# A change to a kernel

A Trainium2 kernel in raw Bass. Each change is traced through the code before it is run; then its result is given, and at the end why.

## The inputs

From the reference program:

~~~python
D_MODEL = 1024
BATCH = 1
SEQ = 512
DEPTH = 1
D_POOL = D_MODEL // 2
POOL_WINDOWS = (2, 4, 8, 16)
POOL_GROUP = D_POOL // len(POOL_WINDOWS)
D_GLA_V = D_MODEL // 2
GLA_HEADS = 4
GLA_DK = (D_GLA_V // 2) // GLA_HEADS
GLA_DV = D_GLA_V // GLA_HEADS
GLA_RANK = 16
GATE_NORM = 16.0
GLA_CHUNK = 64
D_IN = D_POOL + 2 * GLA_HEADS * GLA_DK + 2 * D_GLA_V + 2 * GLA_RANK
N_EXPERTS = 32
N_GROUPS = 4
EXPERTS_PER_GROUP = N_EXPERTS // N_GROUPS
TOP_K = 2
D_FF = 512
MOE_BLOCK = 512
EPS = 1e-6
kernel_name = "hybrid_pool_gla_groupmoe_adaln_encoder"
_drawn_inputs = setup_inputs
def setup_inputs(seed: int = 0) -> dict:
    key = jax.random.key(seed)
    ks = jax.random.split(key, 20)
    f32 = jnp.float32
    nrm = lambda k, shape, scale: jax.random.normal(k, shape, f32) * scale
    L, D = DEPTH, D_MODEL
    return {
        "x": nrm(ks[0], (BATCH, SEQ, D), 1.0),
        "c": nrm(ks[1], (BATCH, D), 1.0),
        "w_mod": nrm(ks[2], (L, D, 6 * D), 0.5 * D ** -0.5),
        "b_mod": nrm(ks[3], (L, 6 * D), 0.02),
        "w_in": nrm(ks[4], (L, D, D_IN), D ** -0.5),
        "w_pool": nrm(ks[5], (L, len(POOL_WINDOWS), POOL_GROUP, POOL_GROUP), POOL_GROUP ** -0.5),
        "pool_scale": 1.0 + nrm(ks[6], (L, D_POOL), 0.02),
        "w_gk_up": nrm(ks[7], (L, 2, GLA_RANK, GLA_HEADS * GLA_DK), GLA_RANK ** -0.5),
        "b_gk": nrm(ks[8], (L, 2, GLA_HEADS * GLA_DK), 0.1),
        "gla_norm_g": 1.0 + nrm(ks[9], (L, GLA_DV), 0.02),
        "w_out": nrm(ks[10], (L, D, D), D ** -0.5),
        "w_router": nrm(ks[11], (D, N_EXPERTS), D ** -0.5),
        "b_router": nrm(ks[12], (N_EXPERTS,), 0.01),
        "w1": nrm(ks[13], (L, N_EXPERTS, D, D_FF), D ** -0.5),
        "w3": nrm(ks[14], (L, N_EXPERTS, D, D_FF), D ** -0.5),
        "w2": nrm(ks[15], (L, N_EXPERTS, D_FF, D), D_FF ** -0.5),
        "final_g": 1.0 + nrm(ks[16], (D,), 0.02),
    }
def setup_inputs(seed=0):
    import zlib
    import numpy as np
    out = dict(_drawn_inputs(seed))
    spreads = {}
    factors = {'pool_scale': 5.452, 'b_gk': 4.255, 'gla_norm_g': 4.331, 'final_g': 2.869}
    for name, (base, spread) in spreads.items():
        noise = np.random.default_rng([zlib.crc32(name.encode()), seed]).standard_normal(out[name].shape)
        drawn = base * np.exp(spread * noise) if base else spread * noise
        out[name] = __import__('jax').numpy.asarray(drawn.astype(out[name].dtype))
    for name, factor in factors.items():
        out[name] = (out[name] * factor).astype(out[name].dtype)
    return out
~~~

## The kernel

This version passes the check below. Parts that the changes do not touch are left out, as marked.

~~~python
from contextlib import ExitStack
import numpy as np
import concourse.bass as bass
# ... lines 4 to 9 stand in the diff
AX_X = mybir.AxisListType.X
P = 128
D = 1024
S = 512
KD = D // P
NT = S // P
DG = 512
WINDOWS = (2, 4, 8, 16)
HEADS, DK, DV = 4, 64, 128
# ... lines 19 to 22 left out
E_N, G_N, EPG = 32, 4, 8
# ... lines 24 to 29 left out
UNIT = 4096
SLOTS = 8
# ... lines 32 to 37 left out
EXTRA_AHEAD = EXTRA_STEPS - EXTRA_UP + 1
A_AHEAD = Y_AHEAD = 2
SC = dict(c=(0, 8), bmod=(8, 24), pscale=(24, 28), bgk=(28, 32), ng=(32, 33), eps=(33, 34))
# ... lines 41 to 48 stand in the diff
    out, at, ed = [], 0, 0
    for w in WINDOWS:
        out.append((at, w // 2, ed))
        at += S + w - 1
# ... lines 53 to 55 left out
def constants():
    r = np.arange(P)
    cp = np.zeros((P, CP_N), np.float32)
    cp[:, 0:128] = np.eye(P)
    cp[:, 128:192] = np.arange(CAP)[None]
    cp[:, 192:200] = -CAP * np.arange(ROUNDS)[None]
    ct = np.zeros((P, CT_N), np.float32)
    ct[:, 0:512] = (np.arange(S) % CHUNK != 0)[None]
# ... lines 64 to 69 stand in the diff
    cm[:, 128:256] = same & (r[:, None] > r[None, :])
    ce = np.zeros((P, EDGE_N), np.float32)
    t = np.arange(S)
    for w, (_, _, ed) in zip(WINDOWS, POOL_AT):
        cnt = np.minimum(t - w // 2 + w - 1, S - 1) - np.maximum(t - w // 2, 0) + 1
# ... lines 75 to 79 left out
JOBS = ([f"mr{i}" for i in range(4)] + ["mcol"] + [f"xT{k}" for k in range(KD)]
        + [f"u{i}" for i in range(4)] + ["r", "q0", "q1", "k0", "k1"] + [f"gk{i}" for i in range(4)]
        + [f"v{i}" for i in range(4)] + [f"yp{i}" for i in range(4)] + [f"g{i}" for i in range(4)]
        + [f"m{a}{i + j}" for i in (4, 6) for a in "rb" for j in range(2)]
        + [f"att{d}{h}" for d in range(2) for h in range(HEADS)]
        + [f"kdt{d}{p}" for d in range(2) for p in range(2)]
# ... lines 86 to 92 stand in the diff
assert len(JOB) == len(JOBS)
STREAM = (["m0", "m1", "m2", "m3", "u", "qk", "v", "g"] + [f"m{i}" for i in range(4, 12)] + ["wo0", "wo1"])
SU = {n: i for i, n in enumerate(STREAM)}
PRE_UNITS = len(STREAM)
SPLIT = ["u", "qk", "v", "g", "wo0", "wo1"]
DEPTH = 4
LAST_JOB = ["u3", "k1", "v3", "g3", "wo03", "wo13"]
OUT_SCALAR = ([f"mr{i}" for i in range(4)] + [f"xT{k}" for k in range(KD)]
              + [f"u{i}" for i in range(4)] + ["r", "q0", "q1", "k0", "k1"] + [f"gk{i}" for i in range(4)]
# ... lines 102 to 113 stand in the diff
def build(nc, A, out, g2_row, x1_row):
    ctx = ExitStack()
    with ctx:
        def sb(name, shape, dt=F32):
            return ctx.enter_context(nc.sbuf_tensor(name, shape, dt))
        def sem(name):
            return ctx.enter_context(nc.semaphore(name))
        first = (nc.sbuf_base + 63) // 64 * 64
        total = SLOTS * UNIT + 4 * UNIT + 3 * D + 960
        def place(name, at, shape, dt=F32):
# ... lines 124 to 130 stand in the diff
        YA = SLOTS * UNIT + 4 * UNIT
        ring = place("ring", 0, [P, SLOTS, UNIT])
        x1 = place("x1", X1, [P, NT, D])
        mid = place("mid", MID, [P, UNIT])
        low = place("low", LOW, [P, UNIT])
# ... lines 136 to 139 left out
        cat_hi = [place("pool_hi", MID + 2048, [P, 4, S], F32R), place("gla_hi", BIG, [P, 4, S], F32R)]
        cat_lo = [place("pool_lo", 5 * UNIT, [P, 4, S], F32R), place("gla_lo", 6 * UNIT, [P, 4, S], F32R)]
# ... lines 142 to 147 left out
        spread = place("spread", YA, [P, 3 * D])
# ... lines 149 to 152 left out
        extra_rows = place("extra_rows", YA, [P, D])
        y_lo = place("y_lo", YA + D, [P, D], F32R)
        slot_tok = place("slot_tok", YA + 2 * D, [P, 2, S], F32R)
        onehot_t = place("onehot", LOW, [P, NT, P], F32R)
        after = place("after", 4 * UNIT, [P, 2 * UNIT])
# ... lines 158 to 163 stand in the diff
            assert at[0] <= 960
            return keep[:, at[0] - n:at[0]]
        cp = take(CP_N)
        ident, iota, offs = cp[:, 0:128], cp[:, 128:192], cp[:, 192:200]
        cols = take(SC_N)
        col = {n: cols[:, a:b] for n, (a, b) in SC.items()}
        wrt = take(KD * E_N).rearrange("p (k e) -> p k e", k=KD)
# ... lines 171 to 176 left out
        count_i = take(PAIRS).bitcast(I32)
        modc = take(16)
        cs = take(KD)
        ssq = take(NT)
        rstd = take(NT)
# ... lines 182 to 188 stand in the diff
        v_s = scr[:, 2048:4096].rearrange("p (t c) -> p t c", t=NT)
        g_s = scr[:, 4096:6144].rearrange("p (h t) -> p h t", h=HEADS)
        up = scr[:, 4096:4096 + POOL_N]
# ... lines 192 to 202 stand in the diff
        rt_s, rt_sel, rt_a, rt_tmp = (rt[:, i * 128:(i + 1) * 128].rearrange("p (t e) -> p t e", t=NT) for i in range(4))
        rt_srt = rt[:, 512:640].rearrange("p (t g e) -> p t g e", t=NT, g=G_N)
        rt_gs, rt_goh = (rt[:, 640 + i * 16:656 + i * 16].rearrange("p (t g) -> p t g", t=NT) for i in range(2))
        rt_in, rt_oh1, rt_oh2 = (scr[:, 1024 + i * 32:1056 + i * 32].rearrange("p (t e) -> p t e", t=NT) for i in range(3))
# ... lines 207 to 210 left out
        acc = mid[:, :].rearrange("p (t n) -> p t n", t=NT)
# ... lines 212 to 219 left out
        cat = low[:, :].rearrange("p (k t) -> p k t", k=KD)
# ... lines 221 to 225 left out
        h2t = low[:, :].rearrange("p (k t) -> p k t", k=KD)
# ... lines 227 to 234 left out
        bank = [ctx.enter_context(nc.psum_tensor(f"bank{i}", [P, 512], F32)) for i in range(8)]
        def sems(names):
            return [sem(n) for n in names.split()]
        landed = [sem(f"landed{i}") for i in range(SLOTS)]
        x_in = [sem(f"x_in{t}") for t in range(NT)]
        cols_in, ident_in, keep_in, tmp_in, small_in, wr_in, bias_in = sems(
            "cols_in ident_in keep_in tmp_in small_in wr_in bias_in")
        job_done, out_scalar, out_vector = sems("job_done out_scalar out_vector")
        vector_chain, pool_chain = sems("vector_chain pool_chain")
        cs_ready, cb_ready, ssq_ready, std_ready, xn_ready = sems("cs_ready cb_ready ssq_ready std_ready xn_ready")
        h_parts, wr_parts, w_hi_ready, w_lo_ready, chunk_used = sems("h_parts wr_parts w_hi_ready w_lo_ready chunk_used")
        cat_hi_ready, cat_lo_ready, h2_hi_ready, h2_lo_ready, x1_saved = sems(
# ... lines 247 to 254 stand in the diff
        a_done, sil_ready, hid_ready, t_done, hidt_ready = sems(
# ... lines 256 to 261 stand in the diff
        w_mod, w_in, w_out = A["w_mod"][0], A["w_in"][0], A["w_out"][0]
        def rows(w):
            return w.rearrange("(k p) n -> p k n", p=P)
# ... lines 265 to 278 left out
        tail_x = ring[:, s0, :].rearrange("p (t n) -> p t n", t=NT)
        tail_g2, tail_fg = ring[:, s0 + 1, 0:D], ring[:, s0 + 1, D:2 * D]
# ... lines 281 to 294 left out
        def used_up(eng, n):
# ... lines 296 to 300 left out
            else:
                eng.wait_ge(job_done, JOB["mr" + name[1:]] + 1)
        @block.sync
        def _(sp):
# ... lines 305 to 320 left out
            for n in range(SLOTS):
                if n < PRE_SLOTS:
                    used_up(sp, [m for m in range(PRE_UNITS) if m % PRE_SLOTS == n][-1])
                elif n == PRE_SLOTS:
                    sp.wait_ge(job_done, JOB["wo13"] + 1)
                    sp.wait_ge(g2_saved, 16)
                elif n == 6:
                    sp.wait_ge(routed, 1)
                    sp.wait_ge(job_done, len(JOBS))
                    sp.wait_ge(out_vector, len(OUT_VECTOR))
# ... lines 331 to 355 left out
            sp.dma_start(tail_g2, g2_row.to_broadcast([P, D])).then_inc(tail_in, 16)
            sp.dma_start(tail_x, x1_row.rearrange("(t p) n -> p t n", p=P)).then_inc(tail_in, 16)
            sp.dma_start(tail_fg, A["final_g"].rearrange("(a n) -> a n", a=1).to_broadcast([P, D])).then_inc(tail_in, 16)
            out_r = out[0].rearrange("(t p) n -> p t n", p=P)
            for t in range(NT):
                sp.wait_ge(fin, t + 1)
                sp.dma_start(out_r[:, t, :], acc[:, t, :]).then_inc(stored, 16)
            sp.wait_ge(stored, 16 * NT)
        def full(eng, name):
            eng.wait_ge(job_done, JOB[name] + 1)
            return bank[JOB[name] % 8]
        def read_out(eng, name):
            if name in OUT_SCALAR:
# ... lines 369 to 374 stand in the diff
            todo = iter(JOBS)
            def start(name):
                assert next(todo) == name, name
                j = JOB[name]
                if j >= 8:
                    read_out(pe, JOBS[j - 8])
                return bank[j % 8]
# ... lines 382 to 385 left out
            def mod_rows(i):
                b = start(f"mr{i}")
                w = slot_in(f"m{i}")
                for k in range(KD):
                    j = k % 4
                    last = mm(b[32 * j:32 * j + 32, :], cb[:, k, :], w[:, k, :], start=k < 4, stop=k >= 4,
                              tile_position=(0, 32 * j), skip_group_check=True)
                last.then_inc(job_done, 1)
# ... lines 394 to 401 left out
            last.then_inc(job_done, 1)
            for k in range(KD):
# ... lines 404 to 409 left out
                last.then_inc(job_done, 1)
# ... lines 411 to 415 left out
            def low_rank():
# ... lines 417 to 420 left out
                last.then_inc(job_done, 1)
            def product(unit_name, names, a_hi, a_lo, stationary_w, ready=None):
                banks = [start(n) for n in names]
                for k in range(KD):
                    c = KD * SPLIT.index(unit_name) + k
                    pe.wait_ge(w_hi_ready, c + 1)
                    pe.wait_ge(w_lo_ready, c + 1)
                    if ready is not None:
                        ready(k)
                    for i, b in enumerate(banks):
                        s_ = slice(i * P, (i + 1) * P)
                        if stationary_w:
                            last = three(b[:, :], a_hi[:, k, :], a_lo[:, k, :], w_hi[:, c % DEPTH, s_], w_lo[:, c % DEPTH, s_],
                                         k, k == KD - 1, True)
                        else:
                            ah, al = (a_hi[:, k], a_lo[:, k]) if unit_name[0] != "w" else (a_hi[k // 4][:, k % 4], a_lo[k // 4][:, k % 4])
                            last = three(b[:, :], ah[:, s_], al[:, s_], w_hi[:, c % DEPTH, :], w_lo[:, c % DEPTH, :],
                                         k, k == KD - 1, False)
                        if k == KD - 1:
                            last.then_inc(job_done, 1)
                    if k < KD - 1:
                        last.then_inc(chunk_used, 1)
# ... lines 443 to 466 left out
            for d in range(2):
                for pr in range(2):
                    b = [start(f"att{d}{2 * pr + hh}") for hh in range(2)]
                    pe.wait_ge(qe_ready, 2 * d + pr + 1)
                    for t in range(NT):
                        c = slice(t * P, (t + 1) * P)
                        for hh in range(2):
                            r = slice(hh * DK, (hh + 1) * DK)
                            last = mm(b[hh][:, c], ke[r, d, pr, c], qe[r, d, pr, c], start=True, stop=True)
                            if t == NT - 1:
                                last.then_inc(job_done, 1)
            for d in range(2):
                for pr in range(2):
# ... lines 480 to 484 left out
                    last.then_inc(job_done, 1)
            mod_pair(8)
            read_out(pe, "v3")
            for d in range(2):
                for pr in range(2):
                    read_out(pe, f"kdt{d}{pr}")
                    b = [start(f"upd{d}{pr}{par}") for par in range(2)]
                    for t in range(NT):
                        for hh in range(2):
                            for par in range(2):
# ... lines 495 to 499 left out
                                if t == NT - 1 and hh == 1:
                                    last.then_inc(job_done, 1)
            mod_pair(10)
            for pr in range(2):
# ... lines 504 to 506 left out
                for t in range(NT):
# ... lines 508 to 517 left out
                    for n, (d, ch, si) in enumerate(parts):
                        c = slice(ch * CHUNK, (ch + 1) * CHUNK)
                        for hh in range(2):
                            r = slice(hh * DK, (hh + 1) * DK)
# ... lines 522 to 555 stand in the diff
                    pe.wait_ge(h2_ready, t + 1)
                    for j in range(4):
                        k = 4 * hf + j
                        last = nc.tensor.transpose(b[:, j * P:(j + 1) * P], h2[:, t, k * P:(k + 1) * P], ident)
# ... lines 560 to 577 stand in the diff
            A1, A3, TB, Y0, Y1, G0, G1, CA = bank
            SUM_BANKS = (TB, CA, Y0, Y1)
            extra_n = pe.alloc_register("pe_extra_rounds")
# ... lines 581 to 729 left out
        def _(act):
# ... lines 731 to 750 left out
            def high_parts(c0, c1):
                for c in range(c0, c1):
                    n = SU[SPLIT[c // KD]]
                    if SPLIT[c // KD][0] == "w":
                        act.wait_ge(scaled, c - 4 * KD + 1)
                    elif c % KD == 0 or c == c0:
                        act.wait_ge(landed[n % PRE_SLOTS], 16 * (n // PRE_SLOTS + 1))
                    part_free(act, c)
                    nc.scalar.copy(w_hi[:, c % DEPTH, :], raw_chunk(c)).then_inc(w_hi_ready, 1)
            read_out(act, "mcol")
            for k in range(KD):
# ... lines 762 to 764 left out
                a(h_tmp[:, k % 2, :], b[:, :], ACT.Identity, bias=modc[:, k:k + 1], scale=modc[:, 8 + k:9 + k]).then_inc(out_scalar, 1)
# ... lines 766 to 769 left out
            for g in range(4):
                b = full(act, f"u{g}")
                o, left, _ = POOL_AT[g]
                nc.scalar.copy(up[:, o + left:o + left + S], b[:, :]).then_inc(out_scalar, 1)
            b = full(act, "r")
            nc.scalar.copy(r_t, b[0:2 * RANK, :]).then_inc(out_scalar, 1)
            high_parts(12, 20)
            for i, name in enumerate(("q0", "q1", "k0", "k1")):
                b = full(act, name)
                dst = (q_s, q_s, k_s, k_s)[i][:, i % 2, :]
                a(dst, b[:, :], ACT.Copy, scale=DK ** -0.5 if i < 2 else 1.0).then_inc(out_scalar, 1)
            for i in range(4):
                b = full(act, f"gk{i}")
                a(la[:, i // 2, i % 2, :], b[:, :], ACT.Identity, bias=col["bgk"][:, i:i + 1]).then_inc(out_scalar, 1)
# ... lines 784 to 788 left out
            for i in range(4):
                act.wait_ge(gate_exp, i + 1)
                a(bb[:, i // 2, i % 2, :], bb[:, i // 2, i % 2, :], ACT.Ln, bias=1.0).then_inc(softplus, 1)
            high_parts(24, 28)
            for g in range(4):
                b = full(act, f"yp{g}")
                a(cat[:, g, :], b[:, :], ACT.Copy, scale=col["pscale"][:, g:g + 1]).then_inc(out_scalar, 1)
            high_parts(28, 32)
            for h in range(HEADS):
                b = full(act, f"g{h}")
                a(g_s[:, h, :], b[:, :], ACT.Silu).then_inc(out_scalar, 1)
            act.wait_ge(b_ready, 4)
            def decays(i):
                d, pr = i // 2, i % 2
                a(qe[:, d, pr, :], bb[:, d, pr, :], ACT.Exp, scale=1.0 / GATE_NORM).then_inc(exp_ready, 1)
                a(ke[:, d, pr, :], bb[:, d, pr, :], ACT.Exp, scale=-1.0 / GATE_NORM).then_inc(exp_ready, 1)
                whole = bb[:, d, pr, :].rearrange("p (c n) -> p c n", n=CHUNK)[:, :, (CHUNK - 1) if d == 0 else 0]
                a(decay[:, i, :], whole, ACT.Exp, scale=1.0 / GATE_NORM).then_inc(exp_ready, 1)
            def mod_part(i):
                b = full(act, f"mr{i}")
                if i >= 6:
                    act.wait_ge(job_done, JOB[f"mb{i - 2}"] + 1)
# ... lines 811 to 818 stand in the diff
                    act.wait_ge(kd_ready, 4)
                nc.scalar.copy(kdtok[:, i // 2, i % 2, :, :].rearrange("p t c -> p (t c)"), b[:, :]).then_inc(out_scalar, 1)
            for i in range(8, 12):
                mod_part(i)
            def high_cat(k):
                nc.scalar.copy(cat_hi[k // 4][:, k % 4, :], cat[:, k, :]).then_inc(cat_hi_ready, 1)
            read_out(act, "yp3")
            act.wait_ge(job_done, JOB["upd111"] + 1)
            for k in range(4):
                high_cat(k)
            act.wait_ge(job_done, JOB["mb11"] + 1)
            act.wait_ge(g2_saved, 16)
# ... lines 831 to 856 stand in the diff
            A1, A3, TB, Y0, Y1, G0, G1, CA = bank
            extra_n = act.alloc_register("act_extra_rounds")
# ... lines 859 to 868 left out
            def gathered(q, buf, first=False):
# ... lines 870 to 873 left out
                nc.scalar.copy(slot_tok[:, buf, :], CA[:, :]).then_inc(pt_ready, 1)
                if not first:
                    act.wait_ge(yl_ready, 2 * q)
                nc.scalar.copy(w_slot[:, buf:buf + 1], A1[:, 0:1]).then_inc(w_ready, 1)
# ... lines 878 to 888 left out
            def pair(it, j, last_pair=False):
# ... lines 890 to 893 left out
                def extra_round(r):
# ... lines 895 to 900 left out
                    nc.scalar.copy(w_slot[:, nb:nb + 1], A1[:, 0:1]).then_inc(extra, 1)
# ... lines 902 to 907 left out
                    nc.scalar.copy(hid_t.rearrange("p k s -> p (k s)"), TB[:, :]).then_inc(extra, 1)
# ... lines 909 to 916 left out
                if last_pair:
                    act.wait_ge(c_done, 8 * p + 8)
                    for hf in range(2):
                        c = slice(hf * 512, (hf + 1) * 512)
                        act.wait_ge(end_ready, hf + 1)
                        nc.scalar.copy(y_hi[:, c], y_end[:, c]).then_inc(yh_ready, 1)
# ... lines 923 to 934 left out
            for t in range(NT):
                act.wait_ge(acc_done, 8 * PAIRS + 2 * t + 2)
                a(x1[:, t, :], acc[:, t, :], ACT.Square, accum_out=ssq[:, t:t + 1]).then_inc(fin_ssq, 1)
                act.wait_ge(fin_ssq, t + 1)
                a(rstd[:, t:t + 1], ssq[:, t:t + 1], ACT.Sqrt, bias=col["eps"], scale=1.0 / D).then_inc(fin_std, 1)
        @block.vector
        def _(dve):
            v = nc.vector
            n_chain = [0]
            def link(ins):
                n_chain[0] += 1
                ins.then_inc(vector_chain, 1)
                dve.wait_ge(vector_chain, n_chain[0])
            dve.wait_ge(cs_ready, 1)
            v.tensor_copy(cb, cs.unsqueeze(2).to_broadcast([P, KD, 32])).then_inc(cb_ready, 1)
            dve.wait_ge(std_ready, 1)
            link(v.reciprocal(rstd, rstd))
            for t in range(NT):
                v.tensor_scalar(xn[:, t, :], x1[:, t, :], rstd[:, t:t + 1], None, ALU.mult).then_inc(xn_ready, 1)
            b = full(dve, "mcol")
            link(v.tensor_tensor(modc, b[:, 0:16], col["bmod"], ALU.add))
            v.tensor_scalar(modc[:, 8:16], modc[:, 8:16], 1.0, None, ALU.add).then_inc(out_vector, 1)
            def low_weights(c0, c1):
                for c in range(c0, c1):
                    dve.wait_ge(w_hi_ready, c + 1)
                    v.tensor_tensor(w_lo[:, c % DEPTH, :], raw_chunk(c), w_hi[:, c % DEPTH, :].bitcast(F32),
                                    ALU.subtract).then_inc(w_lo_ready, 1)
# ... lines 962 to 972 left out
            low_weights(6, 20)
            for i in range(4):
                read_out(dve, f"gk{i}")
                y, t = la[:, i // 2, i % 2, :], bb[:, i // 2, i % 2, :]
# ... lines 977 to 982 stand in the diff
                link(v.scalar_tensor_tensor(y, y, 0.0, t, ALU.min, ALU.subtract))
                if i // 2 == 0:
                    ins = v.tensor_tensor_scan(t, reset, y, 0.0, ALU.mult, ALU.add)
                else:
                    ins = v.tensor_tensor_scan(t[:, ::-1], reset, y[:, ::-1], 0.0, ALU.mult, ALU.add)
                ins.then_inc(b_ready, 1)
            low_weights(24, 28)
            for t in range(NT):
                b = full(dve, f"v{t}")
                v.tensor_copy(v_s[:, t, :], b[:, :]).then_inc(out_vector, 1)
            low_weights(28, 32)
            read_out(dve, "k1")
            def decayed(i):
                d, pr = i // 2, i % 2
                dve.wait_ge(exp_ready, 3 * i + 3)
                v.tensor_tensor(qe[:, d, pr, :], qe[:, d, pr, :], q_s[:, pr, :], ALU.mult)
                v.tensor_tensor(ke[:, d, pr, :], ke[:, d, pr, :], k_s[:, pr, :], ALU.mult).then_inc(qe_ready, 1)
                dve.wait_ge(qe_ready, i + 1)
                v.tensor_tensor(kd[:, d, pr, :].rearrange("p (c n) -> p c n", n=CHUNK),
                                ke[:, d, pr, :].rearrange("p (c n) -> p c n", n=CHUNK),
                                decay[:, i, :].unsqueeze(2).to_broadcast([P, NCH, CHUNK]), ALU.mult).then_inc(kd_ready, 1)
            def mod_row(i):
                b = full(dve, f"mb{i}")
                c = slice((i % 2) * 512, (i % 2 + 1) * 512)
                bias = bias_b[:, (i - 4) * 512:(i - 3) * 512]
                if i < 10:
                    v.scalar_tensor_tensor((g1b, sh2b, sc2b)[(i - 4) // 2][:, c], b[:, :], 1.0 if i in (8, 9) else 0.0, bias,
# ... lines 1010 to 1022 stand in the diff
                for h in range(HEADS):
                    b = full(dve, f"att{d}{h}")
                    if d:
                        read_out(dve, f"att0{h}")
                    m = masks[:, d * P:(d + 1) * P].bitcast(I32).unsqueeze(1).to_broadcast([P, NT, P])
                    v.copy_predicated(att[:, h, :].rearrange("p (t i) -> p t i", t=NT), m,
                                      b[:, :].rearrange("p (t i) -> p t i", t=NT)).then_inc(out_vector, 1)
            mod_row(8)
            mod_row(9)
            for d in range(2):
                for pr in range(2):
# ... lines 1034 to 1039 left out
                    for i, n in enumerate(order):
# ... lines 1041 to 1043 left out
                        else:
                            s_in = st[d][:, pr, n - 1 if d == 0 else n, :]
                            ins = v.scalar_tensor_tensor(s_out, s_in, decay[:, 2 * d + pr, n:n + 1], upd(n), ALU.mult, ALU.add)
                        if i < NCH - 2:
                            link(ins)
                        else:
                            ins.then_inc(out_vector, 2)
            mod_row(10)
            mod_row(11)
            def low_cat(k):
                dve.wait_ge(cat_hi_ready, k + 1)
                v.tensor_tensor(cat_lo[k // 4][:, k % 4, :], cat[:, k, :], cat_hi[k // 4][:, k % 4, :].bitcast(F32),
                                ALU.subtract).then_inc(cat_lo_ready, 1)
            read_out(dve, "mb11")
# ... lines 1058 to 1075 stand in the diff
                return v.tensor_tensor(x1[:, t, c], x1[:, t, c], b[:, :], ALU.add).then_inc(out_vector, 1)
            for t in range(NT):
                residual(0, t)
            low_weights(44, 48)
            for t in range(NT):
                residual(1, t)
            for t in range(NT):
# ... lines 1083 to 1085 left out
                v.tensor_tensor(h2[:, t, :], h2[:, t, :], sh2b, ALU.add).then_inc(h2_ready, 1)
            dve.wait_ge(keep_in, 48)
            read_out(dve, "lg")
            gview = lambda z: z.rearrange("p t (g e) -> p t g e", g=G_N)
            big4 = [P, NT, G_N, EPG]
# ... lines 1091 to 1107 left out
            goh4 = rt_goh.unsqueeze(3).to_broadcast(big4)
            link(v.tensor_tensor(gview(rt_tmp), gview(rt_sel), goh4, ALU.mult))
            link(v.tensor_reduce(rt_in, gview(rt_tmp).rearrange("p t g e -> p t e g"), AX_X, ALU.add))
            link(v.tensor_tensor(rt_srt, rt_srt, goh4, ALU.mult))
            link(v.tensor_reduce(rt_t12, rt_srt[:, :, :, 0:2].rearrange("p t g e -> p t e g"), AX_X, ALU.add))
# ... lines 1113 to 1120 stand in the diff
            link(v.tensor_tensor(gwt[:, :, 0:E_N], gwt[:, :, 0:E_N], rt_m.unsqueeze(2).to_broadcast([P, NT, E_N]), ALU.mult))
            b = full(dve, "rk")
            v.scalar_tensor_tensor(rankm[:, :, 0:E_N], b[:, 0:NT * E_N].rearrange("p (t e) -> p t e", t=NT), 1.0, rt_a,
                                   ALU.add, ALU.mult).then_inc(out_vector, 1)
            read_out(dve, "rk")
# ... lines 1126 to 1129 left out
            v.tensor_reduce(count_f, b[:, 0:E_N].rearrange("p (a e) -> p a e", e=2), AX_X, ALU.max).then_inc(out_vector, 1)
            read_out(dve, "cnt")
            v.tensor_copy(count_i, count_f).then_inc(routed, 1)
# ... lines 1133 to 1137 left out
            def one_hot(q, off, cols_ready, cols_count):
                v.tensor_scalar(rank_pair, rankm[:, :, bass.ds(2 * q, 2)], off, None, ALU.add).then_inc(cols_ready, 1)
# ... lines 1140 to 1156 left out
            for s_, n_ in ((a_done, A_AHEAD), (y_done, Y_AHEAD), (hid_ready, 1), (hidt_ready, 1), (pt_ready, 1),
                           (yh_ready, 2), (yl_ready, 2), (extra, EXTRA_AHEAD)):
                dve.sem_inc(s_, n_)
            dve.wait_ge(routed, 1)
            dve.wait_ge(job_done, len(JOBS))
            dve.wait_ge(out_scalar, len(OUT_SCALAR))
            dve.sem_inc(moe_init, 1)
            one_hot(0, 0.0, rank_cols, 1).then_inc(p_ready, 1)
            dve.wait_ge(moe_init, 3)
# ... lines 1166 to 1176 stand in the diff
                    dve.wait_ge(y_done, 2 * p + 1 + hf + Y_AHEAD)
                    v.scalar_tensor_tensor(y_end[:, c], (Y0, Y1)[hf][:, :], w_slot[:, j % 2:j % 2 + 1], tail_g2[:, c],
                                           ALU.mult, ALU.mult).then_inc(end_ready, 1)
                for hf in range(2):
# ... lines 1181 to 1186 stand in the diff
                    dve.wait_ge(pt_psum, p + 1)
                    one_hot(p + 1, 0.0, rank_cols, p + 2).then_inc(p_ready, 1)
                add_up(p, range(4))
                dve.wait_ge(a_done, 2 * p + 2 + A_AHEAD)
                dve.wait_ge(sil_ready, p + 1)
                v.tensor_tensor(hid, sil, A3[:, :], ALU.mult).then_inc(hid_ready, 1)
                add_up(p, range(4, 8))
                def extra_round(r):
# ... lines 1195 to 1202 left out
                    v.tensor_tensor(hid_x, sil, A3[:, :], ALU.mult).then_inc(extra, 1)
# ... lines 1204 to 1210 left out
                    if last_pair:
                        ins.then_inc(extra, 1)
                        dve.sem_inc(extra_vector, 1)
# ... lines 1214 to 1225 left out
                for j in range(PPI):
                    pair(it, j)
            for j in range(PPI):
# ... lines 1229 to 1234 stand in the diff
                dve.wait_ge(fin_std, t + 1)
                v.reciprocal(rstd[:, t:t + 1], rstd[:, t:t + 1]).then_inc(fin_rec, 1)
                dve.wait_ge(fin_rec, t + 1)
                v.scalar_tensor_tensor(acc[:, t, :], acc[:, t, :], rstd[:, t:t + 1], tail_fg,
                                       ALU.mult, ALU.mult).then_inc(fin, 1)
        @block.gpsimd
        def _(pool):
            g_ = nc.gpsimd
            n_chain = [0]
            def link(ins):
                n_chain[0] += 1
                ins.then_inc(pool_chain, 1)
                pool.wait_ge(pool_chain, n_chain[0])
            pool.wait_ge(job_done, JOB["mcol"] + 1)
            g_.memset(up, 0.0).then_inc(pads_zero, 1)
            pool.wait_ge(tmp_in, 16)
            for g, w in enumerate(WINDOWS):
# ... lines 1252 to 1266 left out
                g_.tensor_tensor(u, src[:, 0:S], u, ALU.subtract).then_inc(pooled, 1)
                pool.wait_ge(pooled, g + 1)
            pool.wait_ge(job_done, JOB["g3"] + 1)
            pool.dma_start(bias_b, A["b_mod"][:, 2 * D:6 * D].to_broadcast([P, 4 * D])).then_inc(bias_in, 16)
            pool.wait_ge(qe_ready, 4)
            g_.memset(scr[:, 0:2048], 0.0).then_inc(att_zero, 1)
            def with_g1(c0, c1):
                for c in range(c0, c1):
# ... lines 1275 to 1279 left out
                    g_.tensor_tensor(w, w, g1b[:, hf * 512:(hf + 1) * 512], ALU.mult).then_inc(scaled, 1)
# ... lines 1281 to 1287 left out
            pool.wait_ge(h2_ready, NT)
            g_.memset(y_hi[:, :].bitcast(F32), 0.0)
            g_.memset(y_lo[:, :].bitcast(F32), 0.0)
            g_.memset(slot_tok[:, 1, :].bitcast(F32), 0.0)
            pool.wait_ge(x1_saved, 16)
            for t in range(NT):
                pool.wait_ge(h2_hi_ready, t + 1)
                g_.tensor_tensor(h2_lo[:, t, :], h2[:, t, :], h2_hi[:, t, :].bitcast(F32), ALU.subtract).then_inc(h2_lo_ready, 1)
# ... lines 1296 to 1301 stand in the diff
    from concourse import mybir as _mybir
    from concourse.bass_utils import run_bass_kernel_spmd as _run
    f32 = _np.float32
    z = {k: _np.asarray(v) for k, v in inputs.items()}
    cp, ct, cm, i32 = constants()
# ... lines 1307 to 1320 left out
    arrays.update(const_keep=cp, const_tmp=ct, masks=cm, iota32=i32)
# ... lines 1322 to 1332 left out
~~~

## The check

Each version is built for the chip and then run in the instruction-level simulator with its race detector on. The run must end, and the outputs must be finite and agree with the reference within bounds. A version can fail by a data race, a semaphore race, a deadlock, NaN or inf, wrong values, a read of memory that it has not written, or a refusal by the build. The simulator fills memory that was never written with NaN and refuses most reads of bytes that still belong to an earlier tile.

## Change 1, to the kernel above

~~~diff
--- before.py
+++ after.py
@@ -4,6 +4,7 @@
 from concourse import mybir
 F32 = mybir.dt.float32
 F32R = mybir.dt.float32r
+BF16 = mybir.dt.bfloat16
 I32 = mybir.dt.int32
 ALU = mybir.AluOpType
 ACT = mybir.ActivationFunctionType
@@ -41,8 +42,8 @@
 SC_N = 34
 CP = dict(ident=(0, 128), iota=(128, 192), off=(192, 200))
 CP_N = 200
-CT = dict(reset=(0, 512), ones=(512, 640), sel=(640, 768), lower=(768, 896))
-CT_N = 896
+CT = dict(reset=(0, 512), ones=(512, 640), sel=(640, 768), lower=(768, 896), fold=(896, 928))
+CT_N = 928
 CM_N = 256
 CE_N = 2 * 26
 def pool_offsets():
@@ -64,6 +65,7 @@
     ct[:, 512:640] = 1.0
     ct[0::32, 640:768] = 1.0
     ct[:, 768:896] = r[:, None] < r[None, :]
+    ct[:, 896:928] = r[:, None] % E_N == np.arange(E_N)[None]
     cm = np.zeros((P, CM_N), np.float32)
     same = r[:, None] // CHUNK == r[None, :] // CHUNK
     cm[:, 0:128] = same & (r[:, None] <= r[None, :])
@@ -86,7 +88,7 @@
         + [f"m{a}{8 + j}" for a in "rb" for j in range(2)]
         + [f"upd{d}{p}{par}" for d in range(2) for p in range(2) for par in range(2)]
         + [f"m{a}{10 + j}" for a in "rb" for j in range(2)]
-        + [f"o{h}" for h in range(HEADS)] + ["ss"] + [f"rb{h}" for h in range(HEADS)]
+        + [f"o{h}" for h in range(HEADS)] + [f"rb{h}" for h in range(HEADS)]
         + [f"wo{hf}{t}" for hf in range(2) for t in range(NT)]
         + [f"hT{t}{hf}" for t in range(NT) for hf in range(2)] + ["lg", "rk", "cnt"])
 JOB = {n: i for i, n in enumerate(JOBS)}
@@ -102,12 +104,12 @@
               + [f"yp{i}" for i in range(4)] + [f"g{i}" for i in range(4)]
               + [f"mr{i}" for i in range(4, 8)]
               + [f"kdt{d}{p}" for d in range(2) for p in range(2)]
-              + [f"mr{i}" for i in range(8, 12)] + ["ss"]
+              + [f"mr{i}" for i in range(8, 12)] + [f"o{h}" for h in range(HEADS)]
               + [f"hT{t}{hf}" for t in range(NT) for hf in range(2)] + ["lg"])
 OUT_VECTOR = (["mcol"] + [f"v{i}" for i in range(4)] + [f"mb{i}" for i in range(4, 8)]
               + [f"att{d}{h}" for d in range(2) for h in range(HEADS)] + ["mb8", "mb9"]
               + [f"upd{d}{p}{par}" for d in range(2) for p in range(2) for par in range(2)]
-              + ["mb10", "mb11"] + [n for h in range(HEADS) for n in (f"o{h}", f"rb{h}")]
+              + ["mb10", "mb11"] + [f"rb{h}" for h in range(HEADS)]
               + [f"wo{hf}{t}" for hf in range(2) for t in range(NT)] + ["rk", "cnt"])
 assert sorted(OUT_SCALAR + OUT_VECTOR) == sorted(JOBS)
 PRE_USES = [len(range(i, PRE_UNITS, PRE_SLOTS)) if i < PRE_SLOTS else 0 for i in range(SLOTS)]
@@ -124,7 +126,7 @@
             n = 1
             for d_ in shape[1:]:
                 n *= d_
-            assert at + n <= total
+            assert at + n <= total or dt == BF16
             return nc.alloc_sbuf_tensor_at(name, shape, dt, offset=first + 4 * at)
         assert first + 4 * total <= nc.sbuf_usable_end
         X1, BIG, MID, LOW = (SLOTS * UNIT + i * UNIT for i in range(4))
@@ -158,6 +160,7 @@
         mrow = after[:, 0:1024].rearrange("p (a n) -> p a n", a=2)
         g2row = after[0:1, 1024:2048]
         bias_b = after[:, UNIT:2 * UNIT]
+        sq = after[:, UNIT + 2048:2 * UNIT].rearrange("p (h t) -> p h t", h=HEADS)
         at = [0]
         def take(n):
             at[0] += n
@@ -182,7 +185,6 @@
         b_rt = take(E_N)
         rank_pair = take(NT * 2).rearrange("p (t e) -> p t e", t=NT)
         decay = take(4 * NCH).rearrange("p (a c) -> p a c", a=4)
-        rst = take(NT * HEADS)
         scr = ring[:, 6:SLOTS, :].rearrange("p a n -> p (a n)")
         q_s = scr[:, 0:1024].rearrange("p (a t) -> p a t", a=2)
         k_s = scr[:, 1024:2048].rearrange("p (a t) -> p a t", a=2)
@@ -192,11 +194,17 @@
         modr = scr[:, 4096:6144]
         base = 4096 + POOL_N
         ct = scr[:, base:base + CT_N + EDGE_N]
-        reset, ones, sel, lower = ct[:, 0:512], ct[:, 512:640], ct[:, 640:768], ct[:, 768:896]
+        reset, ones, sel, lower, fold = (ct[:, a:b] for a, b in CT.values())
         edge = ct[:, CT_N:CT_N + EDGE_N]
         base += CT_N + EDGE_N
-        ta, tb = scr[:, base:base + 528], scr[:, base + 528:base + 1056]
-        base += 1056
+        ta, tb = spread[:, 2 * D:2 * D + 528], scr[:, base:base + 528]
+        rst = logits_t = tb[:, 0:512]
+        base += 528
+        base = (base + 15) // 16 * 16
+        flags = place("flags", 6 * UNIT + base, [P, 3, P], BF16)
+        lower_b, ones_b = flags[:, 0, :], flags[:, 1, :]
+        chosen_b = flags[:, 2, :].rearrange("p (t e) -> p t e", t=NT)
+        base += 192
         assert base <= 2 * UNIT
         att = scr[:, 0:2048].rearrange("p (h n) -> p h n", h=HEADS)
         rt = scr[:, 1280:2048]
@@ -247,8 +255,8 @@
             "cat_hi_ready cat_lo_ready h2_hi_ready h2_lo_ready x1_saved")
         pads_zero, pooled, neg_abs, gate_exp, softplus, b_ready = sems("pads_zero pooled neg_abs gate_exp softplus b_ready")
         exp_ready, qe_ready, kd_ready, att_zero = sems("exp_ready qe_ready kd_ready att_zero")
-        sq_ready, rst_ready, norm_gate, scaled, h2_ready, chosen, routed = sems(
-            "sq_ready rst_ready norm_gate scaled h2_ready chosen routed")
+        ss_done, ss_root, rst_ready, cat_ready, scaled, h2_ready, lgt_done, lgt_out, chosen, routed = sems(
+            "ss_done ss_root rst_ready cat_ready scaled h2_ready lgt_done lgt_out chosen routed")
         g2_saved, moe_init = sems("g2_saved moe_init")
         rank_cols, p_ready, gath, rows_ready, turned, xg_ready, pt_psum, pt_ready, w_ready = sems(
             "rank_cols onehot_ready gathered rows_ready turned xg_ready pt_psum pt_ready w_ready")
@@ -256,6 +264,7 @@
             "up_done sil_ready hid_ready hid_transposed hidt_ready")
         y_done, yh_ready, yl_ready, c_done, acc_done = sems("down_done yh_ready yl_ready combined acc_done")
         extra, extra_vector, extra_c = sems("extra_step extra_vector extra_combined")
+        fin_add, end_pool = sems("fin_add end_pool")
         end_ready, tail_in, fin_mul, fin_ssq, fin_std, fin_rec, fin, stored = sems(
             "end_ready tail_in fin_mul fin_ssq fin_std fin_rec fin stored")
         block = ctx.enter_context(nc.Block())
@@ -369,6 +378,8 @@
                 eng.wait_ge(out_scalar, OUT_SCALAR.index(name) + 1)
             else:
                 eng.wait_ge(out_vector, OUT_VECTOR.index(name) + 1)
+        def partial_bank(t):
+            return bank[JOB[f"hT{t // 2}{t % 2}"] % 8]
         @block.tensor
         def _(pe):
             mm = nc.tensor.matmul
@@ -522,34 +533,46 @@
                             last = mm(b[hh][:, c], st[d][r, pr, si, :], qe[r, d, pr, c], start=False, stop=n == len(parts) - 1)
                             if t == NT - 1 and n == len(parts) - 1:
                                 last.then_inc(job_done, 1)
-            b = start("ss")
-            for h in range(HEADS):
-                pe.wait_ge(sq_ready, h + 1)
-                for t in range(NT):
-                    i = h * NT + t
-                    last = mm(b[:, i:i + 1], cat[:, 4 + h, t * P:(t + 1) * P], ones[:, 0:1], start=True, stop=True)
-            last.then_inc(job_done, 1)
-            pe.wait_ge(rst_ready, 1)
-            for h in range(HEADS):
-                b = start(f"rb{h}")
-                for t in range(NT):
-                    i = h * NT + t
-                    last = mm(b[:, t * P:(t + 1) * P], rst[:, i:i + 1].to_broadcast([P, P]), ident, start=True, stop=True)
-                last.then_inc(job_done, 1)
+            squares = bank[JOB["rb3"] % 8]
+            def sums_of_squares():
+                read_out(pe, "mb11")
+                for h in range(HEADS):
+                    read_out(pe, f"o{h}")
+                    last = mm(squares[32 * h:32 * h + 32, :], ones[:, 0:32], sq[:, h, :], start=True, stop=True,
+                              tile_position=(0, 32 * h), skip_group_check=True)
+                last.then_inc(ss_done, 1)
+            def norms_spread():
+                pe.wait_ge(rst_ready, 1)
+                for h in range(HEADS):
+                    b = norm_banks[h]
+                    r_ = slice(32 * h, 32 * h + 32)
+                    mm(b[:, :], sel[r_, :], rst[r_, :], start=True, stop=True, tile_position=(32 * h, 0)).then_inc(job_done, 1)
             def cat_parts(k):
                 pe.wait_ge(cat_hi_ready, k + 1)
                 pe.wait_ge(cat_lo_ready, k + 1)
+            def cat_parts_and_norms(k):
+                if k == 1:
+                    sums_of_squares()
+                elif k == 3:
+                    norms_spread()
+                cat_parts(k)
+            norm_banks = [start(f"rb{h}") for h in range(HEADS)]
             for hf in range(2):
-                product(f"wo{hf}", [f"wo{hf}{t}" for t in range(NT)], cat_hi, cat_lo, False, cat_parts)
+                product(f"wo{hf}", [f"wo{hf}{t}" for t in range(NT)], cat_hi, cat_lo, False,
+                        cat_parts if hf else cat_parts_and_norms)
             pe.wait_ge(keep_in, 48)
             lg = bank[JOB["lg"] % 8]
+            assert JOB["lg"] - 8 == JOB["hT00"]
             def router(t):
                 read_out(pe, f"hT{t}1")
                 for k in range(KD):
-                    last = mm(lg[:, t * E_N:(t + 1) * E_N], h2t[:, k, t * P:(t + 1) * P], wrt[:, k, :],
-                              start=k == 0, stop=k == KD - 1)
-                return last
-            assert JOB["lg"] - 8 == JOB["hT00"]
+                    j = k % 4
+                    last = mm(partial_bank(t)[32 * j:32 * j + 32, 0:P], wrt[:, k, :], h2t[:, k, t * P:(t + 1) * P],
+                              start=k < 4, stop=k >= 4, tile_position=(0, 32 * j), skip_group_check=True)
+                last.then_inc(lgt_done, 1)
+            def logits(t):
+                pe.wait_ge(lgt_out, t + 1)
+                return mm(lg[:, t * E_N:(t + 1) * E_N], logits_t[:, t * P:(t + 1) * P], fold, start=True, stop=True)
             for t in range(NT):
                 for hf in range(2):
                     b = start(f"hT{t}{hf}")
@@ -560,18 +583,22 @@
                     last.then_inc(job_done, 1)
                 if t > 0:
                     router(t - 1)
+                if t > 1:
+                    logits(t - 2)
+            router(NT - 1)
             start("lg")
-            router(NT - 1).then_inc(job_done, 1)
+            logits(NT - 2)
+            logits(NT - 1).then_inc(job_done, 1)
             b = start("rk")
             pe.wait_ge(chosen, 1)
             for t in range(NT):
                 for u in range(t + 1):
-                    last = mm(b[:, t * E_N:(t + 1) * E_N], lower if u == t else ones, rt_a[:, u, :],
+                    last = mm(b[:, t * E_N:(t + 1) * E_N], lower_b if u == t else ones_b, chosen_b[:, u, :],
                               start=u == 0, stop=u == t)
             last.then_inc(job_done, 1)
             b = start("cnt")
             for u in range(NT):
-                last = mm(b[:, 0:E_N], ones, rt_a[:, u, :], start=u == 0, stop=u == NT - 1)
+                last = mm(b[:, 0:E_N], ones_b, chosen_b[:, u, :], start=u == 0, stop=u == NT - 1)
             last.then_inc(job_done, 1)
             pe.wait_ge(out_vector, len(OUT_VECTOR))
             pe.wait_ge(out_scalar, len(OUT_SCALAR))
@@ -811,8 +838,7 @@
                 nc.scalar.copy(mrow[:, i % 2, :], b[:, :]).then_inc(out_scalar, 1)
             for i in range(4):
                 decays(i)
-            for i in range(4, 8):
-                mod_part(i)
+                mod_part(4 + i)
             for i in range(4):
                 b = full(act, f"kdt{i // 2}{i % 2}")
                 if i == 0:
@@ -831,26 +857,35 @@
             high_parts(32, 36)
             for h in range(HEADS):
                 b = full(act, f"o{h}")
-                a(cat[:, 4 + h, :], b[:, :], ACT.Square).then_inc(sq_ready, 1)
-            b = full(act, "ss")
-            a(rst, b[:, 0:NT * HEADS], ACT.Sqrt, bias=col["eps"], scale=1.0 / DV).then_inc(out_scalar, 1)
+                a(cat[:, 4 + h, :], b[:, :], ACT.Copy, scale=col["ng"])
+                a(sq[:, h, :], b[:, :], ACT.Square).then_inc(out_scalar, 1)
+            act.wait_ge(ss_done, 1)
+            a(rst, bank[JOB["rb3"] % 8][:, :], ACT.Sqrt, bias=col["eps"], scale=1.0 / DV).then_inc(ss_root, 1)
             for k in range(4, KD):
-                read_out(act, f"rb{k - 4}")
+                high_parts(4 * KD + k, 4 * KD + k + 1)
+                act.wait_ge(cat_ready, k - 3)
                 high_cat(k)
-            high_parts(36, 48)
+            high_parts(40, 48)
             for t in range(NT):
                 read_out(act, f"wo1{t}")
                 a(h2[:, t, :], x1[:, t, :], ACT.Square, accum_out=ssq[:, t:t + 1]).then_inc(ssq_ready, 1)
                 act.wait_ge(ssq_ready, NT + t + 1)
                 a(rstd[:, t:t + 1], ssq[:, t:t + 1], ACT.Sqrt, bias=col["eps"], scale=1.0 / D).then_inc(std_ready, 1)
             act.wait_ge(job_done, JOB["wo13"] + 1)
+            def partial_sums(t):
+                act.wait_ge(lgt_done, t + 1)
+                c = slice(t * P, (t + 1) * P)
+                nc.scalar.copy(logits_t[:, c], partial_bank(t)[:, 0:P]).then_inc(lgt_out, 1)
             for t in range(NT):
                 for hf in range(2):
                     b = full(act, f"hT{t}{hf}")
                     dst = h2t[:, 4 * hf:4 * hf + 4, t * P:(t + 1) * P]
                     nc.scalar.copy(dst, b[:, :].rearrange("p (k t) -> p k t", k=4)).then_inc(out_scalar, 1)
+                if t > 0:
+                    partial_sums(t - 1)
                 if t < NT - 1:
                     nc.scalar.copy(h2_hi[:, t, :], h2[:, t, :]).then_inc(h2_hi_ready, 1)
+            partial_sums(NT - 1)
             b = full(act, "lg")
             a(rt_s.rearrange("p t e -> p (t e)"), b[:, 0:NT * E_N], ACT.Sigmoid).then_inc(out_scalar, 1)
             nc.scalar.copy(h2_hi[:, NT - 1, :], h2[:, NT - 1, :]).then_inc(h2_hi_ready, 1)
@@ -977,6 +1012,8 @@
                 v.scalar_tensor_tensor(t, y, -1.0, y, ALU.mult, ALU.min).then_inc(neg_abs, 1)
             low_weights(20, 24)
             dve.wait_ge(tmp_in, 16)
+            v.tensor_copy(lower_b, lower)
+            v.tensor_copy(ones_b, ones)
             for i in range(4):
                 dve.wait_ge(softplus, i + 1)
                 y, t = la[:, i // 2, i % 2, :], bb[:, i // 2, i % 2, :]
@@ -1010,13 +1047,17 @@
                                            ALU.add, ALU.add).then_inc(out_vector, 1)
                 else:
                     v.tensor_tensor(g2row[:, c], b[0:1, :], bias[0:1, :], ALU.add).then_inc(out_vector, 1)
-            for i in range(4):
-                decayed(i)
             dve.wait_ge(h_parts, KD)
             dve.wait_ge(wr_parts, 1)
             dve.wait_ge(bias_in, 16)
-            for i in range(4, 8):
-                mod_row(i)
+            decayed(0)
+            decayed(1)
+            mod_row(4)
+            mod_row(5)
+            decayed(2)
+            decayed(3)
+            mod_row(6)
+            mod_row(7)
             dve.wait_ge(att_zero, 1)
             dve.wait_ge(small_in, 48)
             for d in range(2):
@@ -1058,18 +1099,17 @@
             for k in range(4):
                 low_cat(k)
             low_weights(32, 36)
-            read_out(dve, "ss")
+            dve.wait_ge(ss_root, 1)
             v.reciprocal(rst, rst).then_inc(rst_ready, 1)
             for h in range(HEADS):
-                b = full(dve, f"o{h}")
-                b2 = full(dve, f"rb{h}")
-                v.tensor_tensor(cat[:, 4 + h, :], b2[:, :], g_s[:, h, :], ALU.mult).then_inc(norm_gate, 1)
-                dve.wait_ge(norm_gate, h + 1)
-                v.scalar_tensor_tensor(cat[:, 4 + h, :], b[:, :], col["ng"], cat[:, 4 + h, :], ALU.mult, ALU.mult).then_inc(out_vector, 2)
-            for h in range(HEADS):
-                dve.wait_ge(cat_hi_ready, 4 + h + 1)
+                b = full(dve, f"rb{h}")
+                o_ = cat[:, 4 + h, :]
+                v.tensor_tensor(o_, b[:, :], o_, ALU.mult).then_inc(out_vector, 1)
+                read_out(dve, f"rb{h}")
+                v.tensor_tensor(o_, o_, g_s[:, h, :], ALU.mult).then_inc(cat_ready, 1)
+                low_weights(4 * KD + 4 + h, 4 * KD + 5 + h)
                 low_cat(4 + h)
-            low_weights(36, 44)
+            low_weights(40, 44)
             def residual(hf, t):
                 b = full(dve, f"wo{hf}{t}")
                 c = slice(hf * 512, (hf + 1) * 512)
@@ -1113,8 +1153,8 @@
             first_of(rt_oh1, rt_in, rt_t12[:, :, 0], EPG, iota_e)
             first_of(rt_oh2, rt_in, rt_t12[:, :, 1], EPG, iota_e, taken=rt_oh1)
             link(v.tensor_tensor(rt_oh1, rt_oh1, rt_oh2, ALU.add))
-            v.tensor_tensor(gview(rt_a), goh4, rt_oh1.unsqueeze(2).to_broadcast(big4), ALU.mult).then_inc(chosen, 1)
-            dve.wait_ge(chosen, 1)
+            link(v.tensor_tensor(gview(rt_a), goh4, rt_oh1.unsqueeze(2).to_broadcast(big4), ALU.mult))
+            v.tensor_copy(chosen_b, rt_a).then_inc(chosen, 1)
             link(v.tensor_tensor(gwt[:, :, 0:E_N], rt_a, rt_s, ALU.mult))
             link(v.tensor_reduce(rt_m, gwt[:, :, 0:E_N], AX_X, ALU.add))
             link(v.reciprocal(rt_m, rt_m))
@@ -1166,11 +1206,11 @@
             def at_the_end(p, j):
                 dve.wait_ge(tail_in, 48)
                 dve.wait_ge(acc_done, 8 * p + 8)
-                for t in range(NT):
+                for t in range(2):
                     v.tensor_tensor(acc[:, t, :], acc[:, t, :], tail_g2, ALU.mult).then_inc(fin_mul, 1)
-                for t in range(NT):
+                for t in range(2):
                     dve.wait_ge(fin_mul, t + 1)
-                    v.tensor_tensor(acc[:, t, :], acc[:, t, :], tail_x[:, t, :], ALU.add)
+                    v.tensor_tensor(acc[:, t, :], acc[:, t, :], tail_x[:, t, :], ALU.add).then_inc(fin_add, 1)
                 dve.wait_ge(w_ready, p + 1)
                 for hf in range(2):
                     c = slice(hf * 512, (hf + 1) * 512)
@@ -1181,6 +1221,7 @@
                     c = slice(hf * 512, (hf + 1) * 512)
                     dve.wait_ge(yh_ready, 2 * p + 3 + hf)
                     v.tensor_tensor(y_lo[:, c], y_end[:, c], y_hi[:, c].bitcast(F32), ALU.subtract).then_inc(yl_ready, 1)
+                dve.wait_ge(fin_add, 2)
             def pair(it, j, last_pair=False):
                 p = it * PPI + j
                 if not last_pair:
@@ -1229,6 +1270,8 @@
                 pair(ITERS - 1, j, j == PPI - 1)
             for g in range(8):
                 dve.wait_ge(c_done, 8 * PAIRS + g + 1)
+                if g >= 4:
+                    dve.wait_ge(end_pool, g // 2 - 1)
                 ins = add_group(g, SUM_BANKS[g % 4])
                 ins.then_inc(acc_done, 1)
             for t in range(NT):
@@ -1296,6 +1339,11 @@
             pool.wait_ge(h2_lo_ready, NT)
             pool.wait_ge(job_done, JOB["hT31"] + 1)
             g_.memset(mid[:, :], 0.0).then_inc(moe_init, 2)
+            pool.wait_ge(tail_in, 48)
+            pool.wait_ge(fin_mul, 1)
+            for t in range(2, NT):
+                link(g_.tensor_tensor(acc[:, t, :], acc[:, t, :], tail_g2, ALU.mult))
+                g_.tensor_tensor(acc[:, t, :], acc[:, t, :], tail_x[:, t, :], ALU.add).then_inc(end_pool, 1)
 def kernel(**inputs):
     import numpy as _np
     import concourse.bacc as _bacc
~~~

### Trace

1. The diff, hunk by hunk.
- `BF16` added; `CT` gains `fold` (896:928), `CT_N` 928, filled in `constants`.
- `JOBS` drops "ss"; `o{h}` moves to `OUT_SCALAR`, `rb{h}` stays in `OUT_VECTOR`.
- `place` skips its assert for BF16.
- `sq` = `after[:, 6144:8192]`, the upper half of `bias_b`.
- `rst` leaves `keep`; `rst = logits_t = tb[:, 0:512]`; `ta` moves to `spread`; `flags` is placed in `scr`.
- New semaphores: `ss_done ss_root cat_ready lgt_done lgt_out fin_add end_pool`.
- PE: `sums_of_squares` and `norms_spread` run inside `product("wo0")`; `router` writes `partial_bank(t)`; `logits` folds into `lg`; "rk" and "cnt" take bf16 operands.
- ACT: `decays` and `mod_part` interleave; `o` is read twice; Sqrt reads the rb3 bank; `partial_sums`.
- DVE: flag copies; `decayed` and `mod_row` interleave; norm loop; `chosen_b`; tail split, tiles 2 and 3 go to Pool.

2. Banks. Before the `o` jobs: 4+1+8+4+5+4+4+4+4 = 38, then mr4..mb7 8, att 8, kdt 4, giving 58; mr8..mb9 58-61, upd 62-69, mr10 70, mr11 71, mb10 72, mb11 73. So o0-3 = 74-77 (banks 2-5), rb0-3 = 78-81 (banks 6, 7, 0, 1), wo00-03 = 82-85 (banks 2-5), wo10-13 = 86-89, hT = 90-97, lg 98. The assert holds: 98-8 = 90 = hT00. `squares` is bank 1, last used by mb11; `read_out(pe, "mb11")` frees it.

3. Does the interleaving at `decays`/`mod_part` close a cycle? PE order is mr4, mr5, mb4, mb5, mr6, mr7, mb6, mb7, att. `mod_part(6)` needs `JOB["mb4"] + 1`, which needs only the ACT copy of mr4, issued earlier. On DVE `bias_in` now comes before `decayed(0)`; Pool issues that DMA after `job_done` reaches g3, and only then does `pool.wait_ge(qe_ready, 4)`. g3 does not need `qe_ready`. `mod_row(4)` needs mb4, which PE finishes before it asks for `qe_ready`. The chain resolves.

4. wo0 on PE. `norm_banks` waits for the read-out of jobs 70-73. `product` starts wo00-03, which wait for o0-3; those are now ACT outputs, incremented by the Square. ACT reaches them after `high_parts(32, 36)`, whose `scaled` increments come from Pool. k=1 (c=33): `sums_of_squares`, `ss_done` 1. ACT Sqrt gives `ss_root`, DVE reciprocal gives `rst_ready`, after `low_weights(32, 36)`. k=3 (c=35): `norms_spread` raises `job_done` to 79..82 ahead of wo00, the order of `JOBS`. k=4 (c=36): ACT `high_parts(36, 37)` needs chunk 32 used (k=0, done), DVE h=0 gives `cat_ready` 1, `low_weights(36, 37)`, ACT `high_cat(4)`, DVE `low_cat(4)`. k=7 (c=39) follows the same path with `cat_ready` 4. `part_free` is left out. No cycle appears in the printed lines.

5. Is `sq` free when ACT writes it? It covers `bias_b[:, 2048:4096]`, read by `mod_row(8..11)` as `bias_b[:, (i - 4) * 512:(i - 3) * 512]`. The mb11 bias is bytes of `sq[:, 3]`. ACT has `act.wait_ge(g2_saved, 16)`; the DMA that saves `g2row` must follow DVE's mb11 write, but its wait is among the left-out lines. PE reads `sq[:, h]` after `read_out(pe, f"o{h}")`.

6. Norm path. `squares` gets four column tiles at partitions 0, 32, 64, 96, each with `start=True` in its own quadrant. `norms_spread` uses four row tiles, into four different banks 6, 7, 0, 1; `sel` has ones on partitions 0, 32, 64, 96, so row 32h of `rst` is spread. Bank 1 is overwritten at h=3 after `rst_ready`, which follows the Sqrt that read it. DVE's second write of `o_` follows `read_out(dve, f"rb{h}")`. ACT's Copy into `cat[:, 4 + h]` has no increment of its own, but the Square behind it has, and the Trainium skill (PSUM — Partial Sum Buffer) gives ScalarE's queue as strict FIFO; DVE sees it through `ss_root`.

7. Router. `partial_bank(t)`: t=0 hT00 bank 2, t=1 hT01 bank 3, t=2 hT10 bank 4, t=3 hT11 bank 5. `router(0)` waits for hT01 read out, so bank 2 is free; `router(3)` waits for hT31. `lg` is 98 % 8 = bank 2, shared with partial 0; `logits(0)` waits for `lgt_out` 1, the copy out of it. Later `logits(t)` set `start=True` and only clear bits; earlier columns keep their data. "rk" (99, bank 3) and "cnt" (100, bank 4) come after `logits(3)`, which waited for `lgt_out` 4. `fold` sums partitions e, e+32, e+64, e+96, the four partial rows. `logits_t` overwrites `rst` long after `norms_spread`, with `job_done` at wo13 between them.

8. `flags`. `POOL_N` is about 513+515+519+527 = 2074; base = 4096+2074+928+26+528 = 7652, rounded to 7664, +192 = 7856 ≤ 8192. 384 bf16 is 192 words. The copies follow `tmp_in`; `chosen_b` is read by PE after `chosen` 1; values 0 and 1 are exact in bf16. The later read of `rt_a` is behind the `link`. `flags` aliases `ring` slot 7, and the sync queue refills slot 6 onwards only after `len(JOBS)`. The uses of `ta` are left out.

9. DVE tail. `at_the_end` gives `fin_mul` 1, 2 from the multiplies of t=0, 1 and `fin_add` 1, 2; `dve.wait_ge(fin_add, 2)` orders the adds before `add_group`. For g=4, 5 the wait is `end_pool` ≥ 1, for g=6, 7 it is ≥ 2, which matches tiles 2 and 3. Pool's read of `acc[:, 2:4]` follows `fin_mul` 1, which follows `acc_done` at 8p+8, so the additions that `acc_done` counts are complete. `tail_in` 48 is the full count of three DMAs.

10. Pool's own semaphores. `pool.wait_ge(fin_mul, 1)` is met by the first multiply only; the count passes 1 on its way to 2, and both increments come from one in-order engine. Pool's `link` continues `pool_chain` from its last count. t=2: linked multiply, add, `end_pool` 1; t=3 touches other bytes.

11. Port sharing. DVE and Pool both run two-input ops at once; the Trainium skill (SBUF — State Buffer) describes this as a lock that blocks one until the other ends, not a fault. Pool touches no PSUM. All DVE two-input operands start at partition 0.

12. Operand legality. `a(cat, b, ACT.Copy, scale=col["ng"])` is a pointer scale on a Copy, which the instruction carries. Tile positions match start partitions: (0, 32h) with output at 32h, (32h, 0) with `sel` and `rst` at 32h. In `router`, `wrt[:, k, :]` is [128, 32] stationary, output 32 × 128. The bf16 matmuls have both operands bf16. The tile at row 96 in `norms_spread` is new; the Trainium skill (TensorE: Matmul & The Clock Gate) lists 0/32/64/96 as positions.

13. Weighing. No printed line gives a certain fault. The riskiest new access is ACT's write of `sq` over the bias that DVE reads in `mod_row(8..11)`; `act.wait_ge(g2_saved, 16)` closes it, given the save follows mb11. Next are the aliased `flags` and `ta` regions, whose other users are partly unseen; a slip there would show as a data race. The forecast is a pass, with a data race as the main alternative.

Verdict before the run: it passes the check (chance of passing: 62 in 100).

### Result

The version passed the check.

## Why change 1 passed

A near version failed with a data race:

~~~text
PsumBankConflict: PSUM bank conflict (core 0): Activation READ(bank2) and the earlier PE WRITE(bank2) both use PSUM bank 2, partitions 0-31, and nothing orders them: the earlier instruction is PE instruction #989 and engine Activation is only synchronized with PE instructions through #976.
Prior Instruction I-1905 :  PE Matmult out=[dt.float32@bank2_set+128:[[512, 32], [1, 128]]] in=[dt.float32@low_52_set+2176:[[4096, 128], [1, 128]], dt.float32@keep_54_set+362:[[960, 128], [1, 32]]] start_tensor_calc=False stop_tensor_calc=True tile_size=(128, 32) tile_position=(0, 0) 
[cut]
~~~

From that version to this one (the hunks that bear on the fault; 3 others are left out):

~~~diff
--- before.py
+++ after.py
@@ -91,5 +91,5 @@
         + [f"o{h}" for h in range(HEADS)] + [f"rb{h}" for h in range(HEADS)]
         + [f"wo{hf}{t}" for hf in range(2) for t in range(NT)]
-        + [f"hT{t}{hf}" for t in range(NT) for hf in range(2)] + ["lgT", "lg", "rk", "cnt"])
+        + [f"hT{t}{hf}" for t in range(NT) for hf in range(2)] + ["lg", "rk", "cnt"])
 JOB = {n: i for i, n in enumerate(JOBS)}
 assert len(JOB) == len(JOBS)
@@ -379,4 +379,6 @@
             else:
                 eng.wait_ge(out_vector, OUT_VECTOR.index(name) + 1)
+        def partial_bank(t):
+            return bank[JOB[f"hT{t // 2}{t % 2}"] % 8]
         @block.tensor
         def _(pe):
@@ -560,11 +562,11 @@
                         cat_parts if hf else cat_parts_and_norms)
             pe.wait_ge(keep_in, 48)
-            lgt, lg = bank[JOB["lgT"] % 8], bank[JOB["lg"] % 8]
-            assert (JOB["lgT"] - 8, JOB["lg"] - 8) == (JOB["hT00"], JOB["hT01"])
+            lg = bank[JOB["lg"] % 8]
+            assert JOB["lg"] - 8 == JOB["hT00"]
             def router(t):
                 read_out(pe, f"hT{t}1")
                 for k in range(KD):
                     j = k % 4
-                    last = mm(lgt[32 * j:32 * j + 32, t * P:(t + 1) * P], wrt[:, k, :], h2t[:, k, t * P:(t + 1) * P],
+                    last = mm(partial_bank(t)[32 * j:32 * j + 32, 0:P], wrt[:, k, :], h2t[:, k, t * P:(t + 1) * P],
                               start=k < 4, stop=k >= 4, tile_position=(0, 32 * j), skip_group_check=True)
                 last.then_inc(lgt_done, 1)
@@ -875,5 +876,5 @@
                 act.wait_ge(lgt_done, t + 1)
                 c = slice(t * P, (t + 1) * P)
-                nc.scalar.copy(logits_t[:, c], bank[JOB["lgT"] % 8][:, c]).then_inc(lgt_out, 1)
+                nc.scalar.copy(logits_t[:, c], partial_bank(t)[:, 0:P]).then_inc(lgt_out, 1)
             for t in range(NT):
                 for hf in range(2):
~~~

The weakest place is the router's partial sums, where PE writes and ACT reads PSUM in turns. The deciding rule comes from the Trainium skill (PSUM — Partial Sum Buffer), and the message agrees: two engines may not use one bank and quadrant unordered, even at disjoint columns.

The near version wrote every tile into one bank, `lgt[32 * j:32 * j + 32, t * P:(t + 1) * P]`, which is bank 2 (98 % 8). The prior matmul writes `bank2_set+128`, the columns of `router(1)`. The reader is likely `partial_sums(0)`, which waits only for `lgt_done` 1, the end of `router(0)`. Nothing orders it against `router(1)`.

`partial_bank(t)` gives tiles 0 to 3 the banks 2, 3, 4, 5 (jobs 90 to 93), so `router(1)` writes bank 3 while ACT copies bank 2. Each bank is free through `read_out(pe, f"hT{t}1")`: `out_scalar` then covers hT00 for t=0, hT01 for t=1, hT10 for t=2 and hT11 for t=3. With "lgT" gone, `lg` is job 98, bank 2 again. Its first writer, `logits(0)`, stands behind `pe.wait_ge(lgt_out, t + 1)`, the copy out of that bank. ACT's Sigmoid read waits for `job_done` from `logits(NT - 1)`. A chip run: not run.

The trace in hindsight. Step 7 decided it: banks 2, 3, 4, 5 for `partial_bank(t)`, `lg` on bank 2, closed by `lgt_out`; the job numbers of step 2 recount correctly. Step 13 ranked `sq` as riskiest, while the near run failed at the router bank. Steps 4 (`part_free`), 5 (the wait before the `g2row` save) and 8 (uses of `ta`; `POOL_N` and `EDGE_N` guessed as 2074 and 26) rested on left-out lines. The pass settles these for the simulator: no race on `sq`, `flags` or `ta`, no deadlock, and the build accepted the row tile at 96 and the bf16 operands.

To carry over. When a change pipelines PE writes with ACT reads of PSUM tile by tile, work out each tile's bank number and check that the next tile's matmuls land in a different bank or wait for the read; different columns of one bank and quadrant are not enough.
